# A change to a kernel

A Trainium2 kernel in Tile for eight cores. Each change is traced through the code before it is run; then its result is given, and at the end why.

## The inputs

From the reference program:

~~~python
D_MODEL = 1024
BATCH = 1
SEQ = 256
DEPTH = 2
HEAD_DIM = 64
HEADS_A = 8
HEADS_B = 8
HEADS_C = 8
WIDTH = HEADS_A * HEAD_DIM
N_BRANCH = 3
ROPE_DIM = HEAD_DIM // 4
ROPE_THETA = 500000.0
MOBA_BLOCK = 256
MOBA_TOPK = 3
MOBA_Q_CHUNK = 32
IDX_HEADS = 8
IDX_DIM = 64
DSA_TOPK_MAX = 256
Q_BLOCK = 128
RMS_EPS = 1e-6
SECTION_SIZES = (
    WIDTH, WIDTH, WIDTH, WIDTH,
    WIDTH, WIDTH, WIDTH, WIDTH,
    WIDTH, WIDTH, WIDTH, WIDTH,
    IDX_HEADS * IDX_DIM, IDX_DIM, IDX_HEADS,
    HEADS_C,
    N_BRANCH * D_MODEL,
)
D_IN = sum(SECTION_SIZES)
SPLIT_POINTS = tuple(int(v) for v in np.cumsum(SECTION_SIZES)[:-1])
kernel_name = "hybrid_moba_dsa_fox_gated_trunk"
_drawn_inputs = setup_float32
def setup_float32(seed: int = 0) -> dict:
    key = jax.random.key(0)
    ks = jax.random.split(key, 8)
    x = jax.random.normal(ks[0], (BATCH, SEQ, D_MODEL), jnp.float32)
    norm_gain = 1.0 + 0.05 * jax.random.normal(ks[1], (DEPTH, D_MODEL), jnp.float32)
    w_in = jax.random.normal(ks[2], (DEPTH, D_MODEL, D_IN), jnp.float32) * D_MODEL ** -0.5
    forget_bias = 3.0 + 0.5 * jax.random.normal(ks[3], (DEPTH, HEADS_C), jnp.float32)
    w_branch = jax.random.normal(ks[4], (DEPTH, N_BRANCH, WIDTH, D_MODEL), jnp.float32) * WIDTH ** -0.5
    w_out = jax.random.normal(ks[5], (DEPTH, D_MODEL, D_MODEL), jnp.float32) * (0.5 * D_MODEL ** -0.5)
    final_gain = 1.0 + 0.05 * jax.random.normal(ks[6], (D_MODEL,), jnp.float32)
    return {"x": x, "norm_gain": norm_gain, "w_in": w_in, "forget_bias": forget_bias,
            "w_branch": w_branch, "w_out": w_out, "final_gain": final_gain}
def setup_float32(seed=0):
    import zlib
    import numpy as np
    out = dict(_drawn_inputs(seed))
    spreads = {}
    factors = {'norm_gain': 4.025}
    for name, (base, spread) in spreads.items():
        noise = np.random.default_rng([zlib.crc32(name.encode()), seed]).standard_normal(out[name].shape)
        drawn = base * np.exp(spread * noise) if base else spread * noise
        out[name] = __import__('jax').numpy.asarray(drawn.astype(out[name].dtype))
    for name, factor in factors.items():
        out[name] = (out[name] * factor).astype(out[name].dtype)
    return out
def setup_inputs():
    return {k: jnp.asarray(v).astype(jnp.bfloat16) for k, v in setup_float32(0).items()}
~~~

## The kernel

This version passes the check below. Parts that the changes do not touch are left out, as marked.

~~~python
import math
import numpy as np
import ml_dtypes
import concourse.bass as bass
import concourse.tile as tile
from concourse import mybir
from concourse.masks import make_identity
F32 = mybir.dt.float32
BF = mybir.dt.bfloat16
F16 = mybir.dt.float16
ALU = mybir.AluOpType
ACT = mybir.ActivationFunctionType
AX = mybir.AxisListType
NEG = -1.0e30
MARK = -3.0e38
EPS = 1e-6
def input_shard_spec():
    c8 = ("core_a", "core_b", "hbm")
    return {
        "w_branch": (None, None, None, c8),
        "w_out": (None, None, c8),
        "forget_bias": (None, c8),
        "final_gain": (c8,),
    }
def _tables():
    pos = np.arange(256, dtype=np.float32)
    inv = np.power(np.float32(500000.0), -np.arange(0, 16, 2, dtype=np.float32) / np.float32(16)).astype(np.float32)
    ang = (pos[None, :] * inv[:, None]).astype(np.float32)
    c, s = np.cos(ang).astype(np.float32), np.sin(ang).astype(np.float32)
    C = np.ones((64, 256), np.float32)
    S = np.zeros((64, 256), np.float32)
# ... lines 32 to 35 left out
    eye = np.eye(128, dtype=np.float32)
    le = (i[None, :] <= i[:, None]).astype(np.float32)
    biasq = np.where(le > 0, 0.0, NEG)
    biast = biasq.T
    tri = -1.0 * (i[:, None] <= i[None, :])
    full = -1.0 * np.ones((128, 128))
    perm = np.zeros((128, 128), np.float32)
    perm[[32 * (k // 32) + ((k % 32 + 8) % 16 if k % 32 < 16 else k % 32) for k in range(128)], i] = 1
    bfc = np.concatenate([eye, eye, biasq, biast, tri, full, NEG * eye, perm], 1).astype(np.float32)
    Z = np.zeros((128, 144), np.float32)
# ... lines 46 to 48 left out
    for r in range(8):
        for b, (qo, ko) in enumerate([(128, 0), (128, 128), (0, 0)]):
            for p in range(16):
# ... lines 52 to 54 left out
                cz[r, 32 * b + p, 128:256] = fut
    return rope, bfc, fc, cz
def kernel(tc, ins, outs):
    with tc.manual_schedule():
        _kernel(tc, ins, outs)
def _kernel(tc, ins, outs):
    nc = tc.nc
    out = outs[0]
    V, A, PE, G = nc.vector, nc.scalar, nc.tensor, nc.gpsimd
# ... lines 64 to 72 left out
    RS = 0.125 ** 0.5
    from contextlib import ExitStack
    from itertools import chain
    with ExitStack() as es:
# ... lines 77 to 83 left out
        g16 = cst.tile([8, 128], BF, name="g16")
        nc.scalar.dma_start(out=g16[:], in_=ins["norm_gain"][0].rearrange("(k p) -> k p", p=128))
        eye = cst.tile([128, 128], BF, name="eye")
        make_identity(nc, eye[:])
        xn = sb.tile([128, 2, 1024], BF, name="xn")
        for j in range(2):
            nc.sync.dma_start(out=xn[:, j, :], in_=x_in[128 * j:128 * j + 128, :])
        fc = cst.tile([128, 273], F32, name="fc")
        bfc = cst.tile([128, 8, 128], BF, name="bfc")
        I1, I2 = bfc[:, 0, :], bfc[:, 0:2, :].rearrange("p a b -> p (a b)")
        BQ, BT = bfc[:, 2, :], bfc[:, 3, :]
        TRI = bfc[:, 4, :]
        TRIF = bfc[:, 4:6, :].rearrange("p a b -> p (a b)")
        FUL = bfc[:, 5, :]
        NEGI = bfc[:, 6, :]
        PERM = bfc[:, 7, :]
        I32, ONE1 = fc[:, 0:128], fc[:, 272:273]
        rope = cst.tile([128, 512], F32, name="rope")
# ... lines 102 to 105 left out
        KI, WI, FI, MG = 6656, 6720, 6728, 6736
        WT, WN, WM, WB, WO = [], [], [], [], []
        own = {}
        def weights(l):
            WT.append(wp.tile([128, 8, 4, 128], BF, name=f"wt{l}"))
            WN.append(wp.tile([128, 8, 386], BF, name=f"wn{l}"))
            WM.append(wp.tile([128, 8, 3, 128], BF, name=f"wm{l}"))
            WB.append(wp.tile([128, 3, 4, 128], BF, name=f"wb{l}"))
            WO.append(wp.tile([128, 8, 128], BF, name=f"wo{l}"))
# ... lines 115 to 118 left out
        def load(dst, src, gate=False):
            if gate:
                G.memset(dst if len(dst.shape) == 2 else dst[:, 0], 0.0)
            nc.sync.dma_start(out=dst, in_=src)
        def sect(l, off, n, dyn=True):
            W = w_in[l].rearrange("(k p) c -> p k c", p=128)
            return W[:, :, bass.ds(pid * n + off, n)] if dyn else W[:, :, off:off + n]
        def load_a(l, gate=False):
            load(WT[l][:, :, 0, 0:64], sect(l, offs["qi"], 64), gate)
            if l:
                load(WT[l][:, :, 0, 64:128], sect(l, KI, 64, False))
        def load_c(l, gate=False):
            load(WT[l][:, :, 1, 0:64], sect(l, offs["qC"], 64), gate)
            load(WT[l][:, :, 1, 64:128], sect(l, offs["kC"], 64))
        def load_wf(l):
            with nc.allow_non_contiguous_dma("two columns"):
                load(WN[l][:, :, 192:193], sect(l, WI, 1))
                load(WN[l][:, :, 193:194], sect(l, FI, 1))
        def load_qk(l, t, gate=False):
            for h, c in enumerate("AB"):
                load(WT[l][:, :, 2 + t, 64 * h:64 * h + 64], sect(l, offs["qk"[t] + c], 64), gate and h == 0)
        def load_vg(l, lo, hi, gate=False):
            for n in range(lo, hi):
                c = 64 * n + 2 * (n // 3)
                load(WN[l][:, :, c:c + 64], sect(l, offs["vg"[n // 3] + "ABC"[n % 3]], 64), gate and n == lo)
        def load_m(l, n, gate=False):
            load(WM[l][:, :, n, :], sect(l, MG + 1024 * n, 128), gate)
        def load_b(l, gate=False):
            load(WB[l][:], w_br[l].rearrange("n (p a) c -> p n a c", a=4), gate)
        def load_o(l, gate=False):
            load(WO[l][:], w_o[l].rearrange("(k p) c -> p k c", p=128), gate)
# ... lines 150 to 158 left out
        own["fb"] = cst.tile([128, 2], BF, name="fb")
        with nc.allow_non_contiguous_dma("tiny"):
            load(own["fb"][:], ins["forget_bias"].rearrange("l o -> o l").to_broadcast([128, 2]))
        own["cz"] = cst.tile([80, 256], F32, name="cz")
# ... lines 163 to 166 left out
        def load_small():
            own["xo"] = sb.tile([128, 2, 128], BF, name="xo")
            load(own["xo"][:], x_in[:, bass.ds(pid * 128, 128)].rearrange("(j p) d -> p j d", p=128))
            with nc.allow_non_contiguous_dma("tiny"):
                own["g1"] = cst.tile([128, 1], BF, name="g1")
                load(own["g1"][:], ins["norm_gain"][1:2, bass.ds(pid * 128, 128)].rearrange("o p -> p o"))
                own["fg"] = cst.tile([128, 128], BF, name="fg")
                load(own["fg"][:], ins["final_gain"].rearrange("(o p) -> o p", o=1).to_broadcast([128, 128]))
        D = {}
        shared = []
        def dst(name, shape, dt):
            D[name] = sb.tile(shape, dt, name="d_" + name)
            shared.append(D[name][64:128] if name[:2] == "qi" else D[name][:])
# ... lines 180 to 185 left out
        for j in range(2):
            for n in ("mg0", "ml0", "mg1", "fx"):
                dst(f"{n}{j}", [128, 8, 128], F16)
            D[f"fs{j}"] = sb.tile([128, 9], F32, name=f"d_fs{j}")
# ... lines 190 to 194 left out
        with tc.collective(replica_groups=groups, shared_outs=shared, sems=nsem) as cc:
            sems = dict(zip([*D.keys(), "xh1", "xl1", "oB01", "oB11", "oA11"], cc.sems))
            def send(name, src, half=None, **kw):
                d = D[name][:, 0:8] if name[:2] == "fs" else D[name][:] if half is None else D[name][:, :, 128 * half:128 * half + 128]
                sem = sems[name + "1" if half else name]
                inc = cc.remote_dma_broadcast_einops(d, src, remote_sem=sem, **kw)
                cc.wait_inc(sem, inc, acquire=[d])
            mhalf = cst.tile([128, 2], F32, name="mhalf")
            G.memset(mhalf[:], -0.5)
            thr = cst.tile([80, 1], F32, name="thr")
# ... lines 205 to 207 left out
            hb = cst.tile([48, 64], F32, name="hb")
            G.memset(hb[:], 0.0)
            t16s = {}
            for n in "ABC":
                t16s[n] = cst.tile([128, 2, 128], F16, name="t16" + n)
# ... lines 213 to 216 left out
            for l in range(2):
                VH = sb.tile([128, 2, 3, 65], F16, name=f"VH{l}")
                G.memset(VH[:, :, :, 64:65], 1.0)
                VHs.append(VH)
            I16 = cst.tile([128, 128], F16, name="I16")
            G.tensor_copy(I16[:], eye[:])
            eye2 = cst.tile([128, 128], BF, name="eye2")
            G.tensor_scalar(eye2[:], eye[:], 2.0, None, ALU.mult)
            wz = cst.tile([128, 256], BF, name="wz")
            V.memset(wz[:], 0.0)
            wa = cst.tile([1, 8], F32, name="wa")
            V.memset(wa[:], 0.0)
            A.activation(wa[:], wa[:], ACT.Exp)
            def warm(p, n):
                for _ in range(n):
                    PE.matmul(p[:], wz[:, 128:256], wz[:, 0:p.shape[1]], start=True, stop=True, skip_group_check=True)
            XH = sb.tile([128, 8, 256], BF, name="XH0")
            XL = sb.tile([128, 8, 256], BF, name="XL0")
            ss = sb.tile([128, 2], F32, name="ss0")
            p_a0 = pj.tile([128, 256], F32, name="pj", tag="pj")
            warm(p_a0, 11)
            mm = lambda o, lt, rr, st=False, sp=False: PE.matmul(o, lt, rr, start=st, stop=sp, skip_group_check=True)
            H = [slice(128 * j, 128 * j + 128) for j in range(2)]
            gp = pn.tile([128, 8], BF, name="pn", tag="pn")
            PE.transpose(gp[:], g16[:], eye[0:8, 0:8])
            gTf = cst.tile([128, 8], F32, name="gTf")
            A.activation(gTf[:], gp[:], ACT.Copy)
            junk = tmp.tile([128, 1024], BF, name="junk", bufs=2)
            V.scalar_tensor_tensor(junk[:], xn[:, 0, :], 1.0, xn[:, 0, :], ALU.mult, ALU.mult, accum_out=ss[:, 0:1])
            p_b0 = pj.tile([128, 256], F32, name="pj", tag="pj")
            for k in range(8 + 3):
                if k < 8:
                    pt = pa.tile([128, 256], BF, name="at", tag="at")
# ... lines 250 to 260 left out
            junk = tmp.tile([128, 1024], BF, name="junk", bufs=2)
            A.activation(junk[:], xn[:, 1, :], ACT.Square, accum_out=ss[:, 1:2])
            def norm_r(l, ss_ap):
                ms = sb.tile([128, 2], F32, name=f"ms{l}")
                if l == 1:
                    A.activation(ms[:], ss_ap, ACT.Copy, scale=1.0 / 1024, bias=EPS)
                else:
                    G.tensor_scalar(ms[:], ss_ap, 1.0 / 1024, EPS, ALU.mult, ALU.add)
                r = sb.tile([128, 2], F32, name=f"r{l}")
                G.tensor_tensor(r[:], ms[:], mhalf[:], ALU.pow)
                return r
            def parts(l, r):
                r2 = sb.tile([128, 2, 2], BF, name=f"r2{l}")
                G.tensor_copy(r2[:, 0], r[:])
                G.tensor_tensor(r2[:, 1], r[:], r2[:, 0], ALU.subtract)
                return r2
            fbf = cst.tile([128, 2], F32, name="fbf")
            for l in range(2):
                hp = l == 0
                wt, wn, wm, wb, wo = WT[l], WN[l], WM[l], WB[l], WO[l]
                if l == 1:
                    XH, XL = D["xh"], D["xl"]
                VH = VHs[l]
                def proj_t(t, two, mid=None, p=None, half=8):
                    p = p or pj.tile([128, 256], F32, name="pj", tag="pj")
                    X = (XH, XL) if two else (XH,)
                    w = wt[:, :, t, :] if t < 4 else wm[:, :, t - 4, :]
                    n = 8 * len(X)
                    for i in range(n):
                        if i == half and mid:
                            mid()
                        mm(p[:], w[:, i % 8, :], X[i // 8][:, i % 8, :], i == 0, i == n - 1)
                    return p
                st = {}
                r = None
                sh = tmp.tile([128, 256], F32, name="sh", tag="sh")
                u = tmp.tile([128, 256], F32, name="u", tag="u")
                rb = sb.tile([128, 256], F32, name=f"rb{l}")
                rh = sb.tile([128, 2], F32, name=f"rh{l}")
                rk = sb.tile([80, 128], F32, name=f"rk{l}")
                Cr = sb.tile([128, 256], F32, name=f"Cr{l}")
                Sr = sb.tile([128, 256], F32, name=f"Sr{l}")
                TA = sb.tile([128, 2, 256], F16, name=f"TA{l}")
                TC = sb.tile([64, 2, 2, 256], F16, name=f"TC{l}")
                TQ = sb.tile([128, 2, 256], F16, name=f"TQ{l}")
                TK = sb.tile([128, 2, 256], F16, name=f"TK{l}")
                uc = tmp.tile([64, 2, 256], F32, name="uc", tag="uc", bufs=1)
                wf = sb.tile([128, 2], F32, name=f"wf{l}")
                z = sb.tile([128, 2], F32, name=f"z{l}")
                az = sb.tile([128, 2], F32, name=f"az{l}")
                lf = sb.tile([128, 2], F32, name=f"lf{l}")
                lh = sb.tile([128, 2, 2], F16, name=f"lh{l}")
                rw = sb.tile([128, 2, 256], F32, name=f"rw{l}")
                wk = [sb.tile([80, 128], F32, name=f"wk{l}{i}") for i in range(3)]
                VL = sb.tile([128, 2, 3, 64], F16, name=f"VL{l}") if hp else None
                sg = sb.tile([128, 2, 3, 64], F32, name=f"sg{l}")
                qd, wd = D[f"qi{l}"], D[f"w{l}"]
                cz1 = own["cz"][:, 128:256]
                def spread_r():
                    rbp = pn.tile([128, 256], F32, name="pn", tag="pn")
                    for j in range(2):
                        for h in range(2):
                            mm(rbp[:, H[j]], r2[:, h, j:j + 1].to_broadcast([128, 128]), eye[:], h == j == 0, h == j == 1)
                    return rbp
                def rope_a(p, lo=0):
                    c = slice(lo, lo + p.shape[1])
                    V.stream_shuffle(sh[:, c], p[:], swap)
                    V.tensor_tensor(u[:, c], p[:], rope[:, c], ALU.mult)
                    V.tensor_tensor(sh[:, c], sh[:, c], rope[:, 256 + lo:256 + c.stop], ALU.mult)
                    V.tensor_tensor(TA[:, 0, c], u[:, c], sh[:, c], ALU.add)
                    E = G if c.stop < 256 else V
                    us = tmp.tile([128, 256], F32, name="us", tag="us", bufs=2)
                    E.tensor_tensor(us[:, c], u[:, c], sh[:, c], ALU.add)
                    E.tensor_tensor(TA[:, 1, c], us[:, c], TA[:, 0, c], ALU.subtract)
                    if c.stop < 256:
                        return
                    inc = cc.remote_dma_broadcast_einops(qd[64:128], TA[0:64].rearrange("q h (j s p) -> q h j s p", j=2, s=8),
                                                         remote_sem=sems[f"qi{l}"], rearrange="R q h j S p -> S q h j R p")
                    cc.wait_inc(sems[f"qi{l}"], inc, acquire=[qd[64:128]])
                def tables(rbp):
                    A.activation(rb[:], rbp[:], ACT.Copy, scale=RS)
                    if not hp:
                        G.tensor_copy(rk[:], rb[0:80, 0:128])
                        G.tensor_copy(rk[32:48], rb[32:48, 128:256])
                    else:
                        G.tensor_scalar(rh[:], r[:], 0.5, None, ALU.mult)
                    G.tensor_tensor(Cr[:], rb[:], rope[:, 0:256], ALU.mult)
                    if hp:
# ... lines 349 to 351 left out
                    else:
                        G.tensor_tensor(Sr[:], rb[:], rope[:, 256:512], ALU.mult)
                        G.tensor_scalar(rh[:], r[:], 0.5, None, ALU.mult)
                def qk_c(p):
                    for h in range(2):
                        V.tensor_tensor(uc[:, h, :] if hp else TC[:, 0, h], p[64 * h:64 * h + 64], rb[64 * h:64 * h + 64], ALU.mult)
                    if hp:
                        A.activation(TC[:, 0], uc[:], ACT.Copy)
                def send_w(cols):
                    for j in range(2):
                        if not (hp and j == 0):
                            V.tensor_copy(wf[:, j:j + 1], cols[j][:, 0:1])
                    send(f"w{l}", wf[:], rearrange="R (S p) j -> S (R p) j")
                def forget(cols):
                    if l == 0:
                        V.tensor_copy(fbf[:], own["fb"][:])
                    for j in range(2 if l == 0 else 0):
                        V.tensor_scalar(z[:, j:j + 1], cols[j][:, 1:2], r[:, j:j + 1], fbf[:, l:l + 1], ALU.mult, ALU.add)
                    A.activation(az[:], z[:], ACT.Abs)
                    A.activation(az[:], az[:], ACT.Exp, scale=-1.0)
                    A.activation(az[:], az[:], ACT.Ln, bias=1.0)
                def forget_end():
                    V.scalar_tensor_tensor(lf[:], z[:], 0.0, az[:], ALU.min, ALU.subtract)
                    yield
                    V.tensor_copy(lh[:, 0], lf[:])
                    yield
                    if not hp:
                        return
                    V.tensor_tensor(lh[:, 1], lf[:], lh[:, 0], ALU.subtract)
                    yield
                def roped(p, th):
                    sh = tmp.tile([128, 256], F32, name="shp", tag="shp", bufs=2)
                    pc = tmp.tile([128, 256], F32, name="pc", tag="pc", bufs=2)
                    V.stream_shuffle(sh[:], p[:], swap)
                    A.activation(pc[:], p[:], ACT.Copy)
                    G.tensor_tensor(pc[:], pc[:], Cr[:], ALU.mult)
                    yield
                    V.tensor_tensor(sh[:], sh[:], Sr[:], ALU.mult)
                    G.tensor_tensor(pc[:], pc[:], sh[:], ALU.add)
                    A.activation(th[:, 0, :], pc[:], ACT.Copy)
                    if hp:
                        G.tensor_tensor(th[:, 1, :], pc[:], th[:, 0, :], ALU.subtract)
                    yield
                def roped_pe(p, th):
                    pc = tmp.tile([128, 256], F16, name="pch", tag="pch", bufs=2)
                    A.activation(pc[:], p[:], ACT.Copy)
                    yield
                    rot = pa.tile([128, 256], F32, name="at", tag="at")
                    mm(rot[:], PERM, pc[:], True, True)
                    sh = tmp.tile([128, 256], F32, name="shp", tag="shp", bufs=2)
                    A.activation(sh[:], rot[:], ACT.Copy)
                    G.tensor_tensor(th[:, 1, :], pc[:], Cr[:], ALU.mult)
                    G.tensor_tensor(sh[:], sh[:], Sr[:], ALU.mult)
                    G.tensor_tensor(th[:, 0, :], th[:, 1, :], sh[:], ALU.add)
                    yield
                def idx():
                    for j in (1, 0):
                        n = 128 * (j + 1)
                        p = pa.tile([128, 256], F32, name="at", tag="at")
                        for i, (a, b) in enumerate([(0, 0), (0, 1), (1, 0)]):
                            PE.matmul(p[:, 0:n], qd[:, a, j, :, :].rearrange("q r p -> q (r p)"), TA[:, b, 0:n], start=i == 0, stop=i == 2)
                        V.tensor_scalar(rw[:, j, 0:n], p[:, 0:n], 0.0, wd[:, j:j + 1], ALU.max, ALU.mult)
                def sel():
                    isc = pa.tile([80, 128], F32, name="at", tag="at")
                    mm(isc[:], I1[0:80, 0:80], own["czb"][:], True)
                    for b, (j, ko) in enumerate([(1, 0), (1, 128), (0, 0)]):
                        mm(isc[:], fc[:, 128 + 64 - 32 * b:128 + 144 - 32 * b], rw[:, j, ko:ko + 128], False, b == 2)
                    V.tensor_tensor(wk[0][:], isc[:], rk[:], ALU.mult)
                def natural(p, j, lo, hi, mid=None, at=4):
                    X = (XH, XL) if hp else (XH,)
                    n = 8 * len(X)
                    for i in range(n):
                        if i == at and mid:
                            mid()
                        mm(p[:, 0:hi - lo], X[i // 8][:, i % 8, 128 * j:128 * j + 128], wn[:, i % 8, lo:hi], i == 0, i == n - 1)
                def values(p, j, hi=True, lo=True):
                    pv = p[:, 0:192].rearrange("t (n d) -> t n d", n=3)
                    if hi:
                        A.activation(VH[:, j, :, 0:64], pv, ACT.Copy, scale=r[:, j:j + 1])
                    if hp and lo:
                        V.scalar_tensor_tensor(VL[:, j], pv, r[:, j:j + 1], VH[:, j, :, 0:64], ALU.mult, ALU.subtract)
                def silu(g, j):
                    th = tmp.tile([128, 192], F32, name="thg", tag="thg")
                    gr = tmp.tile([128, 192], F32, name="gr", tag="gr")
                    A.activation(th[:], g, ACT.Tanh, scale=rh[:, j:j + 1])
                    A.activation(gr[:], g, ACT.Copy, scale=rh[:, j:j + 1])
                    if hp or j == 0:
                        G.tensor_scalar(th[:], th[:], 1.0, None, ALU.add)
                    else:
                        return lambda: V.scalar_tensor_tensor(sg[:, j].rearrange("t n d -> t (n d)"), th[:], 1.0, gr[:], ALU.add, ALU.mult)
                    mul = lambda: G.tensor_tensor(sg[:, j].rearrange("t n d -> t (n d)"), th[:], gr[:], ALU.mult)
                    if hp or j == 0:
                        mul()
                    return mul
                m64 = sb.tile([80, 64], F32, name=f"m64{l}")
                plan = {}
                def topk():
                    cur = 0
                    for step in range(15):
                        m8 = m64[:, 8 * (step // 2):8 * (step // 2) + 8]
                        if step % 2 == 0:
                            V.max(out=m8, in_=wk[cur][:])
                        else:
                            nx = 1 if cur != 1 else 2
                            V.match_replace(out=wk[nx][:], in_to_replace=m8, in_values=wk[cur][:], imm_value=MARK)
                            cur = nx
                        next(plan.get(step, iter(())), None)
                        yield
                tk = topk()
                MK = D[f"mk{l}"]
                class Head:
                    def __init__(s, n, Q, K, b):
                        s.n, s.Q, s.K, s.b, s.e, s.h = n, Q, K, b, b + 64, "ABC".index(n)
                        s.rc = None
                    def bias(s):
                        S = s.S = pa.tile([128, 384], F32, name="at", tag="at")
                        mm(S[:, 0:128], I1, BQ, True)
                        mm(S[:, 256:384], I1, BQ)
                        if s.n == "C":
                            for h in range(2 if hp else 1):
                                l0 = lh[:, h, 0:1].to_broadcast([128, 128])
                                l1 = lh[:, h, 1:2].to_broadcast([128, 128])
                                mm(S[:, 0:128], l0, TRI)
                                mm(S[:, 128:384], l0, TRIF)
                                mm(S[:, 256:384], l1, TRI)
                    def scores(s):
                        Q, K, b, e, n = s.Q, s.K, s.b, s.e, s.n
                        pool = (pn, "pn") if hp else (pj, "pj")
                        new = lambda: pool[0].tile([128, 384], F32, name=pool[1], tag=pool[1])
                        S = s.S = new() if n == "B" else s.S
                        parts = [(0, 0), (0, 1), (1, 0)] if hp else [(0, 0)]
                        for a, c in parts if n != "B" else parts[:1]:
                            mm(S[:, 0:128], Q[b:e, c, 0:128], K[b:e, a, 0:128], n == "B" and (a, c) == (0, 0))
                            yield
                            mm(S[:, 128:384], Q[b:e, c, 128:256], K[b:e, a, 0:256])
                            yield
                        if n != "B":
                            return
                        T = s.T = new()
                        st = True
                        for a, c in parts:
                            mm(T[:, 0:256], K[b:e, a, 0:128], Q[b:e, c, 0:256], st)
                            yield
                            mm(T[:, 256:384], K[b:e, a, 128:256], Q[b:e, c, 128:256])
                            yield
                            st = False
                    def mask(s, part=3):
                        S, T = s.S, s.T
                        if part & 1:
                            mm(S[:, 0:128], NEGI, MK[:, 2, :])
                            mm(S[:, 128:384], NEGI, MK[:, 0:2, :].rearrange("q b k -> q (b k)"), False, True)
                        if not part & 2:
                            return
                        mm(T[:, 0:128], MK[:, 2, :], NEGI)
                        mm(T[:, 128:256], MK[:, 0, :], NEGI)
                        mm(T[:, 256:384], MK[:, 1, :], NEGI)
                    def rowmax(s):
                        S = s.S
                        nm = tmp.tile([128, 2], BF, name="nm", tag="nm") if s.n == "B" else tmp.tile([128, 2], F32, name="nmf", tag="nmf")
                        s.nm = nm
                        with nc.allow_low_precision("row max in bf16"):
                            V.tensor_reduce(nm[:, 0:1], S[:, 0:128], AX.X, ALU.max, negate=True)
                            yield
                            V.tensor_reduce(nm[:, 1:2], S[:, 128:384], AX.X, ALU.max, negate=True)
                            yield
                    def rowmax_pieces(s):
                        s.nm = tmp.tile([128, 2], F32, name="nmf", tag="nmf")
                        pm = tmp.tile([128, 6], F32, name="pm", tag="pm", bufs=1)
                        for i in range(6):
                            V.tensor_reduce(pm[:, i:i + 1], s.S[:, 64 * i:64 * i + 64], AX.X, ALU.max)
                            yield
                        V.tensor_reduce(s.nm[:, 0:1], pm[:, 0:2], AX.X, ALU.max, negate=True)
                        V.tensor_reduce(s.nm[:, 1:2], pm[:, 2:6], AX.X, ALU.max, negate=True)
                        yield
                    def expo(s):
                        nm = s.nm
                        s.P = tmp.tile([128, 384], F16, name="P", tag="P")
                        if s.n != "B":
                            s.N = tmp.tile([128, 384], F16, name="N", tag="N")
                            A.activation(s.N[:, 0:128], s.S[:, 0:128], ACT.Exp, bias=nm[:, 0:1])
                            A.activation(s.N[:, 128:384], s.S[:, 128:384], ACT.Exp, bias=nm[:, 1:2])
                            return
                        T = s.T
                        mm(T[:, 0:128], nm[:, 0:1].to_broadcast([128, 128]), I1)
                        mm(T[:, 128:384], nm[:, 1:2].to_broadcast([128, 128]), I2, False, True)
                        A.activation(s.P[:], T[:], ACT.Exp)
                    def turn_pe(s):
                        s.pt = pa.tile([128, 384], F16, name="at", tag="at")
                        for i in range(3):
                            PE.transpose(s.pt[:, 128 * i:128 * i + 128], s.N[:, 128 * i:128 * i + 128], I16[:])
                    def turn_act(s):
                        A.activation(s.P[:], s.pt[:], ACT.Copy)
                    def turn(s):
                        s.turn_pe()
                        s.turn_act()
                    def pv(s, norm=True):
                        O = s.O = pa.tile([128, 2, 65], F32, name="at", tag="at")
                        P, head = s.P, s.h
                        prs = [(0, 0, 0), (1, 1, 0), (1, 2, 1)]
                        for i, (j, blk, ch) in enumerate(prs):
                            mm(O[:, j, :], P[:, 128 * blk:128 * blk + 128], VH[:, ch, head, :], i == 0, not hp and i == 2)
                        if hp:
                            for i, (j, blk, ch) in enumerate(prs):
                                mm(O[:, j, 0:64], P[:, 128 * blk:128 * blk + 128], VL[:, ch, head, :], False, i == 2)
                        if norm:
                            s.norm()
                    def recip(s):
                        if s.rc is None:
                            s.rc = tmp.tile([128, 2], F32, name="rc", tag="rc")
                            V.reciprocal(s.rc[:], s.O[:, :, 64])
                    def norm(s, halves=(0, 1)):
                        O, head = s.O, s.h
                        w = 128 if hp else 64
                        if 0 in halves:
                            s.recip()
                            s.t16 = tmp.tile([128, 2, w], F16, name="t16", tag="t16") if hp else t16s[s.n]
                        rc, t16 = s.rc, s.t16
                        if 0 in halves:
                            s.t32 = tmp.tile([128, 2, 64], F32, name="t32", tag="t32") if hp else s.t16
                        tgt = s.t32
                        for j in halves:
                            V.scalar_tensor_tensor(tgt[:, j, 0:64].rearrange("t (a p) -> t p a", a=4), O[:, j, 0:64].rearrange("t (p a) -> t p a", a=4), rc[:, j:j + 1],
                                                   sg[:, j, head, :].rearrange("t (p a) -> t p a", a=4), ALU.mult, ALU.mult)
                        if hp:
                            if s.n == "B":
# ... lines 577 to 584 left out
                    def lo(s):
                        V.tensor_tensor(s.t16[:, :, 64:128], s.t32[:], s.t16[:, :, 0:64], ALU.subtract)
                    def out(s):
                        w = 128 if hp else 64
                        if s.n == "B" or not hp and s.n == "A":
                            for j in range(2):
                                pt = pa.tile([128, 128], F16, name="at", tag="at")
                                PE.transpose(pt[:], s.t16[:, j, :], I16[:])
                                ot = tmp.tile([128, 128], F16, name="oth", tag="oth", bufs=4)
                                A.activation(ot[0:w], pt[0:w], ACT.Copy)
                                send(f"o{s.n}{l}", ot[0:w], half=j, repeat="R (j p) f -> S (R p) j f", sizes=dict(j=w // 16))
                            return
                        pt = pa.tile([128, 256], F16, name="at", tag="at")
                        for j in range(2):
                            PE.transpose(pt[:, 128 * j:128 * j + 128], s.t16[:, j, :], I16[:])
                        ot = tmp.tile([w, 256], F16, name="ot", tag="ot")
                        A.activation(ot[:], pt[0:w], ACT.Copy)
                        send(f"o{s.n}{l}", ot[:], repeat="R (j p) f -> S (R p) j f", sizes=dict(j=w // 16))
                HA, HB, HC = Head("A", TQ, TK, 0), Head("B", TQ, TK, 64), Head("C", TC[:, :, 0, :], TC[:, :, 1, :], 0)
                def now(g):
                    for _ in g:
                        pass
                def run(*heads):
                    heads = list(heads)
                    while heads:
                        for h in list(heads):
                            if next(h, True):
                                heads.remove(h)
                gated = {}
                def branch(n, merge=True):
                    d = D[f"o{n}{l}"]
                    y = pn.tile([128, 256], F32, name="pn", tag="pn") if hp else pj.tile([128, 256], F32, name="pj", tag="pj")
                    nk = 8 if hp else 4
                    for k in range(nk):
                        mm(y[:], wb[:, "ABC".index(n), k % 4, :], d[:, k, :], k == 0, k == nk - 1)
                    if not merge:
                        return y
                    g = tmp.tile([128, 256], F32, name="gy", tag="gy")
                    V.scalar_tensor_tensor(g[:], gated[n][:], 1.0, y[:], ALU.add, ALU.mult)
                    return g
                def gate(n, mid=None, raw=True):
                    p = proj_t(4 + "ABC".index(n), hp, mid)
                    if raw:
                        gate_raw(n, p)
                    return p
                def gate_raw(n, p):
                    raw = tmp.tile([128, 256], F32, name="raw", tag="raw")
                    if n == "B" or not hp:
                        V.tensor_tensor(raw[:], p[:], rb[:], ALU.mult)
                    else:
                        A.activation(raw[:], p[:], ACT.Copy)
                        G.tensor_tensor(raw[:], raw[:], rb[:], ALU.mult)
                    gated[n] = raw
                def gtanh(n):
                    A.activation(gated[n][:], gated[n][:], ACT.Tanh, scale=0.5 / RS)
                left = [(n, i) for n in ("ACB" if hp else "CBA") for i in range(16 if hp else 8)]
                gp = {}
                def pump(m):
                    for _ in range(m):
                        n, i = left.pop(0)
                        if i == 0:
                            gp[n] = pj.tile([128, 256], F32, name="pj", tag="pj") if hp or n == "A" else pn.tile([128, 256], F32, name="pn", tag="pn")
                        mm(gp[n][:], wm[:, i % 8, "ABC".index(n), :], (XH, XL)[i // 8][:, i % 8, :], i == 0, i == (15 if hp else 7))
                def gates_seen():
                    seen = tmp.tile([128, 2], F32, name="seen", tag="seen")
                    nj = 2 if hp else 1
                    V.tensor_copy(seen[:, 0:nj], sg[:, 0:nj, 0, 0])
                    yield
                if hp:
# ... lines 654 to 666 left out
                    pnat = [pn.tile([128, 194], F32, name="pn", tag="pn") for _ in range(2)]
                    cols = [p[:, 192:194] for p in pnat]
                    natural(pnat[0], 0, 0, 194)
                    values(pnat[0], 0, lo=False)
                    next(gT1)
                    natural(pnat[1], 1, 0, 194)
                    V.tensor_copy(wf[:, 0:1], cols[0][:, 0:1])
                    values(pnat[0], 0, hi=False)
                    send_w(cols)
                    load_m(0, 1, True)
                    load_b(0)
                    own["czb"] = cst.tile([80, 128], BF, name="czb")
# ... lines 679 to 684 left out
                    load_vg(1, 0, 1)
                    values(pnat[1], 1, lo=False)
                    forget(cols)
                    idx()
                    values(pnat[1], 1, hi=False)
                    next(gT2)
                    pg = [pj.tile([128, 192], F32, name="pj", tag="pj") for _ in range(2)]
                    natural(pg[0], 0, 194, 386)
                    sel()
                    natural(pg[1], 1, 194, 386)
                    silu(pg[0][:], 0)
                    silu(pg[1][:], 1)
                    fe = forget_end()
                    plan.update({0: fe, 1: fe, 2: fe})
                    for _ in range(3):
                        next(tk)
# ... lines 701 to 703 left out
                    mc, ma = HC.rowmax(), HA.rowmax()
                    plan.update({7: mc, 8: mc, 10: ma, 11: ma})
                    for _ in range(6):
                        next(tk)
# ... lines 708 to 710 left out
                    for _ in range(3):
                        next(tk)
                    plan[13] = gates_seen()
                    HA.expo()
                    pump(5)
# ... lines 716 to 718 left out
                    pump(4)
                    HA.pv(False)
                else:
                    pw = pn.tile([128, 2, 2], F32, name="pn", tag="pn")
                    cols = [pw[:, j, :] for j in range(2)]
                    p_a = [pj.tile([128, 128], F32, name="pj", tag="pj") for _ in range(2)]
                    warm(p_a[0], 4)
                    def narrow(j):
                        for i in range(16):
                            mm(pw[:, j, :], (XH, XL)[i // 8][:, i % 8, H[j]], wn[:, i % 8, 192:194], i == 0 and j == 0, i == 15)
                    tail_sum(0)
                    for j in range(2):
                        for i in range(16):
                            mm(p_a[j][:], wt[:, i % 8, 0, :], (XH, XL)[i // 8][:, i % 8, H[j]], i == 0, i == 15)
                        if j == 0:
                            tail_sum(1)
                            rope_a(p_a[0])
                    sp = pn.tile([128, 2], F32, name="pn", tag="pn")
                    for j in range(2):
                        PE.matmul(sp[:, j:j + 1], D["ss"][:, 128 * j:128 * j + 128], ONE1[0:8], start=True, stop=True)
                    r = norm_r(1, sp[:])
                    narrow(0)
                    narrow(1)
                    pt = pa.tile([128, 256], F32, name="at", tag="at")
                    for j in range(2):
                        PE.transpose(pt[:, H[j]], xo[:, H[j]], I32)
                    xt = sb.tile([128, 2, 256], BF, name="xt")
                    A.activation(xt[:, 0], pt[:], ACT.Copy)
                    rope_a(p_a[1], 128)
                    r2 = parts(1, r)
                    send_w(cols)
                    V.tensor_tensor(xt[:, 1], pt[:], xt[:, 0], ALU.subtract)
                    fgh = cst.tile([128, 128], F32, name="fgh")
                    V.tensor_scalar(fgh[:], own["fg"][:], 0.5, None, ALU.mult)
                    load_vg(1, 3, 6, True)
                    for n in (0, 2, 1):
                        load_m(1, n)
                    load_b(1)
                    def mid():
                        tables(spread_r())
                        for j in range(2):
                            A.activation(z[:, j:j + 1], cols[j][:, 1:2], ACT.Identity, scale=r[:, j:j + 1], bias=fbf[:, 1:2])
                        idx()
                    p_b = proj_t(1, False, mid=mid, half=5)
                    qk_c(p_b)
                    forget(cols)
                    p_1 = proj_t(2, False, mid=sel, half=1)
                    gT1 = roped_pe(p_1, TQ)
                    next(gT1)
                    p_2 = proj_t(3, False, mid=lambda: next(gT1), half=4)
                    fe = forget_end()
                    plan.update({1: fe, 2: fe})
                    for _ in range(5):
                        next(tk)
                    gT2 = roped_pe(p_2, TK)
                    next(gT2)
                    pnat = [pn.tile([128, 386], F32, name="pn", tag="pn") for _ in range(2)]
                    HA.bias()
                    HC.bias()
                    run(HC.scores())
                    now(gT2)
                    A.activation(wa[:], wa[:], ACT.Tanh)
                    natural(pnat[0], 0, 0, 386)
                    values(pnat[0], 0)
                    silu(pnat[0][:, 194:386], 0)
                    mx = HC.rowmax_pieces()
                    plan.update({i: mx for i in range(7, 14)})
                    for _ in range(9):
                        next(tk)
                    HC.expo()
                    natural(pnat[1], 1, 0, 386, lambda: run(HB.scores(), HA.scores()), 5)
                    values(pnat[1], 1)
                    silu_mul = silu(pnat[1][:, 194:386], 1)
                    HC.turn()
                    pump(4)
                for _ in tk:
                    pass
                V.tensor_tensor(hb[0:16], m64[0:16], m64[32:48, ::-1], ALU.max)
                V.tensor_tensor(hb[32:48], m64[0:16], m64[32:48, ::-1], ALU.max)
                V.tensor_copy(thr[64:80], m64[64:80, 63:64])
                V.tensor_reduce(thr[0:48], hb[:], AX.X, ALU.min)
                if l == 0:
                    HC.recip()
                    G.tensor_copy(WT[1][0:80, 0, 2, 0:1], thr[:])
                    load_qk(1, 0)
                mk = sb.tile([80, 128], BF, name=f"mk{l}")
                V.scalar_tensor_tensor(mk[:], wk[0][:], thr[:], cz1, ALU.is_lt, ALU.max)
                for b in range(3):
                    inc = cc.remote_dma_broadcast_einops(MK[:, b, :], mk[32 * b:32 * b + 16, :], remote_sem=sems[f"mk{l}"], repeat="R p f -> S (R p) f")
                cc.wait_inc(sems[f"mk{l}"], 3 * inc, acquire=[MK[:]])
                if l == 1:
                    load_o(1, True)
                if hp:
                    HC.norm()
                    HA.recip()
                    HC.lo()
                    HA.norm()
                    pump(4)
                    HB.mask(1)
                    HC.out()
                    gate_raw("A", gp["A"])
                    HB.mask(2)
                    now(HB.rowmax())
                    pump(3)
                    HB.expo()
                    HA.out()
                    pump(5)
                    gate_raw("C", gp["C"])
                    HB.pv()
                    pump(10)
                    HB.out()
                    load_qk(1, 1, True)
                    pump(4)
                    gate_raw("B", gp["B"])
                    gtanh("C")
                    gtanh("A")
                    gtanh("B")
                else:
                    now(HA.rowmax())
                    HA.expo()
                    now(gates_seen())
                    HB.mask()
                    now(HB.rowmax())
                    silu_mul()
                    pump(3)
                    HC.pv()
                    pump(2)
                    HB.expo()
                    HA.turn_pe()
                    pump(3)
                    HA.turn_act()
                    HC.out()
                    HB.pv()
                    HA.pv()
                    pump(3)
                    HB.out()
                    pump(2)
                    HA.out()
                    gate_raw("C", gp["C"])
                    gtanh("C")
                    pump(1)
                    gate_raw("B", gp["B"])
                    gtanh("B")
                    pump(6)
                    gate_raw("A", gp["A"])
                    gtanh("A")
                nk = 8 if hp else 4
                def half(n, j):
                    y = pa.tile([128, 128], F32, name="at", tag="at")
                    for k in range(nk):
                        mm(y[:], wb[:, "ABC".index(n), k % 4, :], D[f"o{n}{l}"][:, k, H[j]], k == 0, k == nk - 1)
                    return y
                g1, g2, m16, s32 = [], [], [], []
                def scaled(n, y, j):
                    g = tmp.tile([128, 128], F32, name="gy" + n, tag="gy" + n)
                    V.scalar_tensor_tensor(g[:], gated[n][:, H[j]], 1.0, y[:], ALU.add, ALU.mult)
                    return g
                def merged(j):
                    m16.append(sb.tile([128, 2 if hp else 1, 128], F16, name=f"m16{l}{j}"))
                    V.tensor_tensor(m16[j][:, 0, :], gc[j], g2[j][:], ALU.add)
                    send(f"mg{l}{j}", m16[j][:, 0, :], repeat="R p f -> S p R f")
                def lows(j):
                    V.tensor_tensor(m16[j][:, 1, :], s32[j][:], m16[j][:, 0, :], ALU.subtract)
                    send(f"ml{l}{j}", m16[j][:, 1, :], repeat="R p f -> S p R f")
                def sums(j):
                    s32.append(tmp.tile([128, 128], F32, name="s32", tag="s32"))
                    V.tensor_tensor(s32[j][:], gc[j], g2[j][:], ALU.add)
                gc, ys = [], []
                order = "CAB" if hp else "CBA"
                add1 = lambda j, E=V: E.tensor_tensor(gc[j], gc[j], g1[j][:], ALU.add)
                if hp:
                    for j in range(2):
                        ys.append([half(n, j) for n in order])
                        gc.append(scaled("C", ys[j][0], j)[:])
                        if j == 1:
                            lows(0)
                        g1.append(scaled("A", ys[j][1], j))
                        add1(j)
                        g2.append(scaled("B", ys[j][2], j))
                        merged(j)
                        sums(j)
                    lows(1)
                else:
                    C0, B0, C1 = half("C", 0), half("B", 0), half("C", 1)
                    gc.append(scaled("C", C0, 0)[:])
# ... lines 904 to 913 left out
                if hp:
                    g1f = cst.tile([128, 1], F32, name="g1f")
                    V.tensor_scalar(g1f[:], own["g1"][:], 0.5, None, ALU.mult)
                    s1 = sb.tile([1, 256], F32, name="s1")
                nh = 2 if hp else 1
                y = [pa.tile([128, 128], F32, name="at", tag="at") for _ in range(2)]
# ... lines 920 to 930 left out
                sq = [sb.tile([128, 128], F32, name=f"sq{l}{j}") for j in range(2)]
                xs = [sb.tile([128, 3 - nh, 128] if l else [128, 2, 128], F16, name=f"xs{l}{j}") for j in range(2)]
                for j in range(2):
# ... lines 934 to 939 left out
                    else:
                        s2 = sb.tile([128, 1], F32, name=f"s2{j}")
# ... lines 942 to 945 left out
                if hp:
                    xo = sb.tile([128, 256], F32, name="xo1")
                    for j in range(2):
                        A.activation(xo[:, H[j]], y[j][:], ACT.Copy, scale=0.5)
                def tail_sum(j, sq=sq):
                    sp = pn.tile([1, 128], F32, name="pn", tag="pn")
                    PE.matmul(sp[:], ONE1, sq[j][:], start=True, stop=True)
                    A.activation(s1[:, H[j]], sp[:], ACT.Copy)
                    if j == 1:
                        send("ss", s1[:], repeat="R p f -> S (R p) f")
                        load_vg(1, 1, 3, True)
        res = sb.tile([128, 2, 1024], BF, name="res")
        rv = res[:].rearrange("p j (r e) -> p j r e", r=8)
        ov = out[0].rearrange("(j p) d -> p j d", p=128)
        rf = [sb.tile([128, 1], F32, name=f"rf{j}") for j in range(2)]
        for j in range(2):
            V.tensor_reduce(rf[j][:], D[f"fs{j}"][:], AX.X, ALU.add)
            G.tensor_tensor(rf[j][:], rf[j][:], mhalf[:, 0:1], ALU.pow)
        for j in range(2):
# ... lines 965 to 973 left out
~~~

## The check

Each version is built for the chip and then run in the instruction-level simulator with its race detector on. The run must end, and the outputs must be finite and agree with the reference within bounds. A version can fail by a data race, a semaphore race, a deadlock, NaN or inf, wrong values, a read of memory that it has not written, or a refusal by the build. The simulator fills memory that was never written with NaN and refuses most reads of bytes that still belong to an earlier tile. Tile gives a tile its slot at its first write; tiles of one tag take their slots in the order in which the code first writes them, while other ready work may be reordered; a deadlock over slots is found when the kernel is built.

## Change 1, to the kernel above

~~~diff
--- before.py
+++ after.py
@@ -435,14 +435,10 @@
                     gr = tmp.tile([128, 192], F32, name="gr", tag="gr")
                     A.activation(th[:], g, ACT.Tanh, scale=rh[:, j:j + 1])
                     A.activation(gr[:], g, ACT.Copy, scale=rh[:, j:j + 1])
-                    if hp or j == 0:
-                        G.tensor_scalar(th[:], th[:], 1.0, None, ALU.add)
-                    else:
+                    if not hp:
                         return lambda: V.scalar_tensor_tensor(sg[:, j].rearrange("t n d -> t (n d)"), th[:], 1.0, gr[:], ALU.add, ALU.mult)
-                    mul = lambda: G.tensor_tensor(sg[:, j].rearrange("t n d -> t (n d)"), th[:], gr[:], ALU.mult)
-                    if hp or j == 0:
-                        mul()
-                    return mul
+                    G.tensor_scalar(th[:], th[:], 1.0, None, ALU.add)
+                    G.tensor_tensor(sg[:, j].rearrange("t n d -> t (n d)"), th[:], gr[:], ALU.mult)
                 m64 = sb.tile([80, 64], F32, name=f"m64{l}")
                 plan = {}
                 def topk():
@@ -780,10 +776,10 @@
                     A.activation(wa[:], wa[:], ACT.Tanh)
                     natural(pnat[0], 0, 0, 386)
                     values(pnat[0], 0)
-                    silu(pnat[0][:, 194:386], 0)
+                    silu_mul0 = silu(pnat[0][:, 194:386], 0)
                     mx = HC.rowmax_pieces()
-                    plan.update({i: mx for i in range(7, 14)})
-                    for _ in range(9):
+                    plan.update({i: mx for i in range(8, 15)})
+                    for _ in range(10):
                         next(tk)
                     HC.expo()
                     natural(pnat[1], 1, 0, 386, lambda: run(HB.scores(), HA.scores()), 5)
@@ -836,7 +832,7 @@
                 else:
                     now(HA.rowmax())
                     HA.expo()
-                    now(gates_seen())
+                    silu_mul0()
                     HB.mask()
                     now(HB.rowmax())
                     silu_mul()
~~~

### Trace

1. Hunks in diff order, without judgement.
- `silu`: layer 1 (`not hp`) now returns a lambda for both `j`, which runs `V.scalar_tensor_tensor` into `sg[:, j]`. Layer 0 keeps the two G instructions and returns None. Touched: `th` (tag "thg") and `gr` (tag "gr"), each [128, 192] F32, and `sg`.
- Layer 1 middle: the lambda for j = 0 is kept as `silu_mul0`. The plan keys for `mx` move from 7..13 to 8..14, and the `next(tk)` count goes from 9 to 10.
- Layer 1 tail: `now(gates_seen())` becomes `silu_mul0()`, so the `seen` copy of `sg[:, 0:1, 0, 0]` goes away in layer 1.

2. Does every caller of `silu` still get what it uses? Layer 0 calls `silu(pg[0][:], 0)` and `silu(pg[1][:], 1)` as statements, so the None result is dropped. With `hp` true the code falls through to `G.tensor_scalar(th...)` and `G.tensor_tensor(sg...)`, the same two instructions as before in the same order. Layer 1 makes two calls, both bound (`silu_mul0`, `silu_mul`), and both lambdas are called once in the tail. The closure holds its own `j`, `th` and `gr`, since each call of `silu` has its own frame; j = 0 and j = 1 are not mixed up.

3. Who writes `sg[:, 0]` in layer 1 before its first read? Formerly G wrote it inside `silu`. Now the write is at `silu_mul0()`, after `HA.expo()`. The readers are the `norm` instructions, `sg[:, j, head, :]`. In layer 1 these are reached through `HC.pv()`, `HB.pv()` and `HA.pv()`, where `norm=True`. The tail reads in order `silu_mul0()`, `HB.mask()`, `now(HB.rowmax())`, `silu_mul()`, `pump(3)`, `HC.pv()`. Both halves of `sg` are traced as written before the first reader. The other printed reader is `gates_seen`, whose layer 1 call is removed and whose layer 0 use at `plan[13]` still follows the layer 0 writes. Part of `norm` (577 to 584) is left out, under `if hp`, so it does not concern layer 1.

4. Is the write ordered with the reads, now that both are on VectorE? The Trainium skill's VectorE page warns that program order there does not make a same-engine read after write safe. Here the accesses go through tile `sg`, and Tile records the read-after-write dependency and emits the semaphore. `manual_schedule` fixes the issue order; no `tile_critical` or untracked address is used around these lines. In addition, `HB.rowmax`, `silu_mul` and the reciprocal stand between. The A to V edge is tracked the same way: `th` and `gr` are written by `A.activation` and read by the new V instruction. The removed `seen` copy was only a read into a tile that nothing else reads, so no value depended on it; the wait that it carried was for G's write, which no longer exists.

5. Does the longer life of `th` and `gr` exhaust slots? `th0` and `gr0` are first written at `silu(pnat[0]...)` and now stay until `silu_mul0()`, while `th1` and `gr1` are first written at `silu(pnat[1]...)`, before it. Two of each tag must be live together. The `tmp` pool line is left out, but its default depth can be bounded: `gate_raw` allocates tag "raw" without `bufs`, and in layer 0 `gated["A"]`, `gated["C"]` and `gated["B"]` are all written before `gtanh("C")` and are read again by `scaled` in the merge. Three "raw" tiles must be live at once, on A, G and V work that follows all three writes, so the default is at least 3. "thg" and "gr" carry no `bufs` either, hence at least 3 slots each. Across the kernel there are four tiles per tag; with three slots the fourth (layer 1, j = 1) takes the slot of layer 0, j = 0, whose G readers finish without needing anything later. No slot wait becomes a cycle, and no SBUF is added.

6. Does `rowmax_pieces` still finish before `HC.expo()`? The generator yields after each of 6 partial maxima, then runs the two final reductions and yields: 7 advances. The keys `range(8, 15)` are 8, 9, 10, 11, 12, 13, 14, also 7. Advance 1 (step 8) writes `pm[:, 0:1]` from `S[:, 0:64]`; advance 4 (step 11) reads `S[:, 192:256]`; advance 6 (step 13) reads `S[:, 320:384]`; advance 7 (step 14) writes both columns of `nm`. If the last advance fell after `HC.expo()`, the bias read there would be unwritten memory, so the count of `next(tk)` matters.

7. Five `next(tk)` calls run steps 0 to 4. The loop of 10 runs steps 5 to 14. In `topk`, `next(plan.get(step...))` comes before `yield`, so the fifteenth `next` executes step 14 with its plan entry and returns at the yield, raising no StopIteration. `nm` is thus complete when `HC.expo()` is traced. The later `for _ in tk: pass` resumes, finds `range(15)` exhausted, and does nothing. The keys 1 and 2 with `fe` are untouched: `lf` at step 1, `lh[:, 0]` at step 2, both before `HC.bias()`.

8. Is the top-k work itself changed? Step 14 is `V.max` into `m64[:, 56:64]`; it was issued in the trailing loop and is now issued earlier. `hb`, `thr` and `mk` follow it as before. `wk` alternation is by `cur`, independent of the plan.

9. Could the moved instructions form a queue cycle? V's steps 5 to 14 need `wk`, `m64` and HC's `S`. `run(HC.scores())` is issued on PE before them and waits on nothing from those steps. `HC.expo` on A waits for step 14; V up to there waits for no later A instruction. `HC.S` is released after `expo`, and the next "at" tile in code order is `s.pt` in `HC.turn()`, after it. In the tail, `silu_mul0` waits on A activations issued far ahead of `HA.expo`, and `HA.rowmax` on V precedes both. No back edge appears.

10. Operand rules: the j = 0 lambda has F32 SBUF inputs `th`, `gr` starting at partition 0, both in quadrant 0, an immediate scalar, and output `sg[:, 0]` viewed as [128, 192]. GpSimd only loses work. The value is still (tanh + 1) times `gr` in fp32, so the numbers agree closely.

11. Do the removed G instructions leave any send or load unordered? `cc.wait_inc` and the sends keep their own increments and counts; `load_o(1, True)` keeps its memset and DMA dependency through `WO[1]`. Nothing read the G results except through `sg`.

12. Weighing: no fault was found. The riskiest access is the late V write of `sg[:, 0]` with `th0` and `gr0` held across `silu(…, 1)`; it is closed by the three simultaneous "raw" tiles for slots and by `silu_mul0()` standing before `HC.pv()` for order. The forecast is a pass.

Verdict before the run: it passes the check (chance of passing: 95 in 100).

### Result

The version passed the check.

## Why change 1 passed

A near version read memory that it had not written, or went out of bounds:

~~~text
concourse.bass_interp.WorkerFailure: Worker process crashed during simulation: 1 (exit code 1), 2 (exit code 1), 3 (exit code 1), 4 (exit code 1), 5 (exit code 1), 6 (exit code 1), 7 (exit code 1), 8 (exit code 1)
Worker 1 raised RuntimeError: Attempt to read data for sbuf tensor nmf_1227 (id: 186) accessed memory that's uninitialized
(The other workers' errors are in this exception's `raised`, and on stderr.)
~~~

From that version to this one:

~~~diff
--- before.py
+++ after.py
@@ -780,5 +780,5 @@
                     mx = HC.rowmax_pieces()
                     plan.update({i: mx for i in range(8, 15)})
-                    for _ in range(9):
+                    for _ in range(10):
                         next(tk)
                     HC.expo()
~~~

The easiest place to break is the pairing of the plan keys with the `next(tk)` count. `rowmax_pieces` needs 7 advances: six partial maxima, then the two final reductions that write `s.nm[:, 0:1]` and `s.nm[:, 1:2]`. With `range(8, 15)` the last advance falls on step 14. Five earlier `next(tk)` calls cover steps 0 to 4, and `for _ in range(10):` covers 5 to 14, so both columns of `nm` are written before `HC.expo()` reads them as `bias=nm[:, 0:1]` and `bias=nm[:, 1:2]`.

The near version keeps `range(9)`. It stops after step 13, the sixth advance, so `HC.expo()` is issued before the final reductions, which come only in the later `for _ in tk:`. Its message names a tile `nmf` as uninitialized, the name that `rowmax_pieces` gives `s.nm`; that this is HC's tile in layer 1 follows from the one differing line.

The move of the gate product is sound as well: `silu_mul0()` writes `sg[:, 0]` before `HC.pv()` reaches `norm`, and layer 0 keeps its two Pool instructions. The rule comes from the code: a generator's writes exist only once it has been advanced past them.

On a chip. No chip run of this version is shown, and a pass in the simulator leaves that open.

The trace in hindsight. The forecast was right. Steps 6 and 7 decided it: 7 advances against 7 keys, and 5 + 10 calls reaching step 14; the near version's message confirms the danger step 6 named. Step 5 inferred the depth of the left-out `tmp` pool from the three live "raw" tiles; the build settles that the slots suffice. Step 9 holds on recount in "the next "at" tile in code order is `s.pt` in `HC.turn()`": between `HC.expo()` and `HC.turn()` the code runs `run(HB.scores(), HA.scores())`, but in layer 1 HB takes "pj" tiles and HA uses its existing `S`, so no "at" tile intervenes. One detail of step 5 is wrong without harm: after the three "raw" writes of layer 0 the printed readers are `gtanh` on A and `scaled` on V, with no G work among them, and the bound of three slots stands.

To carry over. When the steps at which a plan advances a generator are shifted, count its advances and the `next` calls, and check that the last write is issued before the first instruction that reads its result.
